# A change to a kernel

A Trainium2 kernel in raw Bass. Each change is traced through the code before it is run; then its result is given, and at the end why.

## The inputs

From the reference program:

~~~python
D_MODEL = 1024
BATCH = 1
SEQ = 1024
DEPTH = 1
DEC_BATCH = 1
DEC_SEQ = 32
PAST_LEN = 1024
CHUNK = 64
Q_BLOCK = 128
HEAD_DIM = 64
FOX_HEADS = 8
DSA_HEADS = 8
DSA_KV_HEADS = 2
IDX_HEADS = 4
IDX_DIM = 64
IDX_TOPK_MAX = 256
ROPE_THETA = 500000.0
ROT_DIM = HEAD_DIM // 4
FOX_WIDTH = FOX_HEADS * HEAD_DIM
DSA_WIDTH = DSA_HEADS * HEAD_DIM
DSA_KV_WIDTH = DSA_KV_HEADS * HEAD_DIM
MIX_WIDTH = FOX_WIDTH + DSA_WIDTH
D_FF = -(-8 * D_MODEL // (3 * 256)) * 256
ALPHA = (2 * DEPTH) ** 0.25
BETA = (8 * DEPTH) ** -0.25
LN_EPS = 1e-5
FORGET_BIAS_INIT = 3.0
IN_SIZES = (FOX_WIDTH, FOX_WIDTH, FOX_WIDTH, FOX_HEADS,
            DSA_WIDTH, DSA_KV_WIDTH, DSA_KV_WIDTH, IDX_HEADS * IDX_DIM, IDX_DIM, IDX_HEADS)
IN_WIDTH = sum(IN_SIZES)
IN_VALUE_PARTS = (2, 6)
kernel_name = "fox_dsa_hybrid_stream_step"
_drawn_inputs = setup_inputs
def setup_inputs(seed: int = 0) -> dict:
    key = jax.random.key(seed)
    ks = jax.random.split(key, 20)
    f32 = jnp.float32
    n = lambda k, s: jax.random.normal(k, s, f32)
    x_prompt = n(ks[0], (BATCH, SEQ, D_MODEL))
    x_sample = n(ks[1], (DEC_BATCH, DEC_SEQ, D_MODEL))
    cache_fox_k = n(ks[2], (DEPTH, DEC_BATCH, PAST_LEN, FOX_HEADS, HEAD_DIM))
    cache_fox_v = n(ks[3], (DEPTH, DEC_BATCH, PAST_LEN, FOX_HEADS, HEAD_DIM)) * BETA
    cache_fox_logf = jax.nn.log_sigmoid(FORGET_BIAS_INIT + n(ks[4], (DEPTH, DEC_BATCH, PAST_LEN, FOX_HEADS)))
    cache_dsa_k = n(ks[5], (DEPTH, DEC_BATCH, PAST_LEN, DSA_KV_HEADS, HEAD_DIM))
    cache_dsa_v = n(ks[6], (DEPTH, DEC_BATCH, PAST_LEN, DSA_KV_HEADS, HEAD_DIM)) * BETA
    cache_idx_k = n(ks[7], (DEPTH, DEC_BATCH, PAST_LEN, IDX_DIM))
    col_scale = jnp.concatenate([jnp.full((sz,), BETA if i in IN_VALUE_PARTS else 1.0, f32)
                                 for i, sz in enumerate(IN_SIZES)])
    w_in = n(ks[8], (DEPTH, D_MODEL, IN_WIDTH)) * D_MODEL ** -0.5 * col_scale
    b_forget = FORGET_BIAS_INIT + 0.5 * n(ks[9], (DEPTH, FOX_HEADS))
    w_out = n(ks[10], (DEPTH, MIX_WIDTH, D_MODEL)) * MIX_WIDTH ** -0.5 * BETA
    ln1_g = 1.0 + 0.05 * n(ks[11], (DEPTH, D_MODEL))
    ln1_b = 0.02 * n(ks[12], (DEPTH, D_MODEL))
    w_gate = n(ks[13], (DEPTH, D_MODEL, D_FF)) * D_MODEL ** -0.5
    w_up = n(ks[14], (DEPTH, D_MODEL, D_FF)) * D_MODEL ** -0.5 * BETA
    w_down = n(ks[15], (DEPTH, D_FF, D_MODEL)) * D_FF ** -0.5 * BETA
    ln2_g = 1.0 + 0.05 * n(ks[16], (DEPTH, D_MODEL))
    ln2_b = 0.02 * n(ks[17], (DEPTH, D_MODEL))
    return {"x_prompt": x_prompt, "x_sample": x_sample,
            "cache_fox_k": cache_fox_k, "cache_fox_v": cache_fox_v, "cache_fox_logf": cache_fox_logf,
            "cache_dsa_k": cache_dsa_k, "cache_dsa_v": cache_dsa_v, "cache_idx_k": cache_idx_k,
            "w_in": w_in, "b_forget": b_forget, "w_out": w_out, "ln1_g": ln1_g, "ln1_b": ln1_b,
            "w_gate": w_gate, "w_up": w_up, "w_down": w_down, "ln2_g": ln2_g, "ln2_b": ln2_b}
def setup_inputs(seed=0):
    import zlib
    import numpy as np
    out = dict(_drawn_inputs(seed))
    spreads = {}
    factors = {'cache_fox_k': 2.694,
     'cache_fox_logf': 8.0,
     'cache_dsa_k': 3.407,
     'cache_idx_k': 3.069,
     'ln1_b': 2.841,
     'ln2_b': 2.88}
    for name, (base, spread) in spreads.items():
        noise = np.random.default_rng([zlib.crc32(name.encode()), seed]).standard_normal(out[name].shape)
        drawn = base * np.exp(spread * noise) if base else spread * noise
        out[name] = __import__('jax').numpy.asarray(drawn.astype(out[name].dtype))
    for name, factor in factors.items():
        out[name] = (out[name] * factor).astype(out[name].dtype)
    return out
~~~

## The kernel

This version passes the check below. Parts that the changes do not touch are left out, as marked.

~~~python
import concourse.bass as bass
from concourse import mybir
F32 = mybir.dt.float32
F32R = mybir.dt.float32r
BF16 = mybir.dt.bfloat16
FP16 = mybir.dt.float16
I32 = mybir.dt.int32
I8 = mybir.dt.int8
I16 = mybir.dt.int16
U16 = mybir.dt.uint16
ALU = mybir.AluOpType
ACT = mybir.ActivationFunctionType
P = 128
D = 1024
KD = D // P
SEQ, NEW, PAST = 1024, 32, 1024
ROWS = SEQ + NEW
# ... lines 18 to 26 left out
D_FF = -(-8 * D // (3 * 256)) * 256
# ... lines 28 to 50 left out
NSEG = len(SEG)
# ... lines 52 to 58 left out
def f32(ap):
    return ap.bitcast(F32)
class Places:
    def __init__(self, nc, start, end):
        self.nc, self.at, self.end = nc, start, end
# ... lines 64 to 71 left out
def build(nc, d):
# ... lines 73 to 101 left out
    c["loaded"] = [nc.alloc_semaphore(f"loaded{i}") for i in range(NT + 1)]
    c["loaded_at"] = [0] * (NT + 1)
    d["down_a"] = nc.dram_tensor("down_a", (7, NB, P, 4 * P), F32, kind="Internal").ap()
    d["down_w"] = nc.dram_tensor("down_w", (4, NB, P, 4 * P), F32, kind="Internal").ap()
    d["kept"] = nc.dram_tensor("kept_rows", (4, P, D), F32, kind="Internal").ap()
# ... lines 107 to 113 stand in the diff
    dsa(nc, d, c)
    c["loaded_at"] = [x + (48, 48, 48, 32, 32, 16, 16, 16, 16)[i] for i, x in enumerate(c["loaded_at"])]
    mix_and_ffn(nc, d, c)
IX = (IDX_H + 1) * HD
# ... lines 118 to 121 left out
          ("fk", [(C_FK, 256)], True), ("fk", [(C_FK + 256, 256)], True),
          ("fq", [(C_FQ, 256)], True), ("fq", [(C_FQ + 256, 256)], True)]
NG = len(GROUPS)
FK = [g[0] for g in GROUPS].index("fk")
# ... lines 126 to 131 stand in the diff
for _g, (_name, _, _tr) in enumerate(GROUPS):
    if _tr:
        UNITS += [(_g, _m, _c) for _m in range(2) for _c in range(NCH)]
    else:
# ... lines 136 to 141 left out
def stack_even(sp, c, c_, to):
    lower, upper, cols = slice(0, HD), slice(HD, P), slice(0, SEQ)
# ... lines 144 to 146 left out
    for part in (lower, upper):
        sp.dma_start(f32(k_hi[part, cols]), f32(c["kT_hi"][lower, c_, cols])).then_inc(c["stacked_even"], 16)
        sp.dma_start(f32(k_lo[part, cols]), f32(c["kT_lo"][lower, c_, cols])).then_inc(c["stacked_even"], 16)
def stack_odd(sp, c, c_):
    lower, upper, cols = slice(0, HD), slice(HD, P), slice(0, SEQ)
    for to, of in (("qT_hi", "qT_lo"), ("kT_hi", "kT_hi"), ("kT_lo", "kT_lo")):
        sp.dma_start(f32(c[to][lower, c_, cols]), f32(c[of][upper, c_, cols])).then_inc(c["stacked_odd"], 16)
def project(nc, d, c):
    from contextlib import ExitStack
    with ExitStack() as ctx:
        def sem(name):
            return ctx.enter_context(nc.semaphore(name))
        tr, rest, end = c["t_region"], c["rest"], c["end"]
        pl = Places(nc, rest, end)
        x_hi = pl("x_hi", [P, KD, ROWS], F32R)
        x_lo = pl("x_lo", [P, KD, ROWS], F32R)
        first = Places(nc, pl.at, pl.at + 4 * KD * 256)
# ... lines 164 to 176 left out
        x_raw = a("x_raw", [P, KD, ROWS], F32)
# ... lines 178 to 187 left out
        w0_raw = b("w0_raw", [P, KD, width(0)], F32)
        w0_hi = b("w0_hi", [P, KD, width(0)], F32R)
        w0_lo = b("w0_lo", [P, KD, width(0)], F32R)
# ... lines 191 to 204 left out
        want = pl("want", [P, NSEG], F32)
# ... lines 206 to 209 left out
        most = pl("most", [P, NSEG], F32)
# ... lines 211 to 215 left out
        pj = ctx.enter_context(nc.psum_tensor("pj", [P, 2, 512], F32))
        pi = ctx.enter_context(nc.psum_tensor("pi", [P, 6 * 512], F32))
        allowed, lowered, offset = (pi[:, c0:c0 + NSEG] for c0 in (1024, 1032, 1040))
        x_loaded, loaded_at = c["loaded"], c["loaded_at"]
        x_hi_done, x_lo_done = sem("x_hi_done"), sem("x_lo_done")
        w0_loaded, w_loaded, w_hi_done, w_lo_done = sem("w0_loaded"), sem("w_loaded"), sem("w_hi_done"), sem("w_lo_done")
# ... lines 222 to 230 left out
        step = sem("step")
# ... lines 232 to 239 left out
        x_rows = d["xT"].rearrange("(k p) n -> k p n", p=P)
# ... lines 241 to 261 left out
        def ranks(j):
# ... lines 263 to 265 left out
            return pi[0:SEG[j][2], at:at + SEG[j][3]]
        def junk(j):
            rows, L = SEG[j][2:]
            if j == NSEG - 1:
                return key_buf[0:rows, :].bitcast(I8)[:, 3072:3072 + L]
            return pi[0:rows, 0:L]
        def marks(i, j):
            at = i * 896
# ... lines 274 to 284 stand in the diff
            return 16 * sum(len(GROUPS[i][1]) for i in range(1, g + 1))
        def stage_value(i):
            return sum({"dkv": 32, "fq": 0}.get(GROUPS[UNITS[STAGED[j]][0]][0], 16)
                       for j in range(i % NSTAGE, i + 1, NSTAGE))
# ... lines 289 to 293 left out
        def ready_in_slot(u):
            k = u - AFTER[0]
            rows = sum(not GROUPS[UNITS[v][0]][2] for v in AFTER)
            return (4 * min(k, rows) + 5 * max(0, k - rows) + 4) // 3
        IDX = [(j, h) for j in range(NSEG) for h in range(IDX_H)]
        last = OF_GROUP[1][IX_GAP]
        BEFORE, BETWEEN = range(last), last
# ... lines 301 to 304 left out
        def _(sp):
            def load_w(g):
                if g >= 2:
                    sp.wait_ge(w_hi_done, g)
                    sp.wait_ge(w_lo_done, g)
                at = 0
                for c0, n in GROUPS[g][1]:
                    sp.dma_start(weights(g)[0][:, :, at:at + n], w_cols[:, :, c0:c0 + n])\
                        .then_inc(w_loaded, 16)
                    at += n
            (c0, n0), (c1, n1) = GROUPS[0][1]
# ... lines 316 to 327 stand in the diff
            for g in range(NG):
                name = GROUPS[g][0]
                if g + 2 < NG:
                    load_w(g + 2)
# ... lines 332 to 384 left out
        def _(act):
            def split_w(g):
# ... lines 387 to 391 left out
                nc.scalar.copy(hi[:, :, 0:n], raw[:, :, 0:n]).then_inc(w_hi_done, 1)
            def copy_out(u):
# ... lines 394 to 420 left out
                nc.scalar.copy(dst, bank(u, rows, n)).then_inc(unit_out, 1)
            def index_hi():
                for t, r0, rows in TILES:
                    act.wait_ge(i_tr, t + 1)
                    src = pi[:, (t % 6) * 512:(t % 6) * 512 + 3 * P].rearrange("p (a r) -> p a r", a=3)
                    nc.scalar.copy(iT_hi[:, :, r0:r0 + rows], src[:, :, 0:rows]).then_inc(i_hi, 1)
            def planes(j):
# ... lines 428 to 430 left out
                nc.scalar.copy(hi_plane(j), halves.bitcast(I16)[:, 1:2 * L:2])
                nc.scalar.copy(lo_plane(j), halves.bitcast(U16)[:, 0:2 * L:2]).then_inc(planes_done, 1)
            def index_relu():
# ... lines 434 to 437 left out
                for n, (j, h) in enumerate(IDX):
# ... lines 439 to 443 left out
                    nc.scalar.activation(relu[n % 2][0:rows, 0:L], pi[0:rows, o:o + L], ACT.Relu)\
                        .then_inc(i_relu, 1)
                    if n in PIECES[PARTS - 1::PARTS]:
                        take(FILLERS[n // PARTS])
# ... lines 448 to 462 stand in the diff
                    split_w(g + 1)
                copy_out(u)
            for u in BEFORE:
# ... lines 466 to 473 left out
            def count(plane, j, bias, into):
# ... lines 475 to 477 left out
                rows, col = SEG[j][2], slice(COL[j], COL[j] + 1)
# ... lines 479 to 511 left out
        def _(pool):
# ... lines 513 to 527 left out
            def split_w(g):
# ... lines 529 to 531 left out
                nc.gpsimd.tensor_tensor(lo[:, :, 0:n], raw[:, :, 0:n], f32(hi[:, :, 0:n]), ALU.subtract)\
                    .then_inc(w_lo_done, 1)
# ... lines 534 to 585 left out
        def _(pe):
            def unit(u, ks=range(KD)):
                g, t, ch = UNITS[u]
                n = width(g)
                _, hi, lo = weights(g)
                if ks[0] == 0:
                    if u and u == OF_GROUP[g][0]:
                        pe.wait_ge(w_lo_done, g + 1)
                    if before_in_bank(u) is not None:
                        pe.wait_ge(unit_out, before_in_bank(u) + 1)
# ... lines 596 to 603 stand in the diff
                        pairs = [(hi[:, k, cols], x_hi[:, k, rows]), (hi[:, k, cols], x_lo[:, k, rows]),
                                 (lo[:, k, cols], x_hi[:, k, rows])]
                    else:
                        _, r0, nr = TILES[t]
                        out = bank(u, nr, n)
                        xh, xl = x_hi[:, k, r0:r0 + nr], x_lo[:, k, r0:r0 + nr]
                        pairs = [(xh, hi[:, k, 0:n]), (xh, lo[:, k, 0:n]), (xl, hi[:, k, 0:n])]
                    for i, (l, r) in enumerate(pairs):
                        mm = nc.tensor.matmul(out, l, r, start=(k == 0 and i == 0), stop=(k == KD - 1 and i == 2))
                if ks[-1] == KD - 1:
                    mm.then_inc(unit_done, 1)
            def index_transposes():
                pe.wait_ge(consts, 5)
                for t, r0, rows in TILES:
# ... lines 618 to 621 left out
                    for a_ in range(3):
                        mm = nc.tensor.transpose(pi[:, o + a_ * P:o + a_ * P + rows],
                                                 ix_row[0:rows, t, a_ * P:(a_ + 1) * P], ident[0:rows, 0:rows])
                    mm.then_inc(i_tr, 1)
            def index_scores():
# ... lines 627 to 629 left out
                for n, (j, h) in enumerate(IDX):
# ... lines 631 to 634 left out
                    part, q = slice(HD * (h % 2), HD * (h % 2) + HD), h // 2
                    if t < NT:
                        qs = slice(t * P, t * P + P)
                        for k0 in range(0, L, 512):
                            ks = slice(k0, min(L, k0 + 512))
                            out = pi[:, o + ks.start:o + ks.stop]
# ... lines 641 to 643 left out
                    else:
                        for k0 in range(0, PAST, 512):
                            nc.tensor.matmul(pi[0:NEW, o + k0:o + k0 + 512], iT_new[part, q, :],
                                             past_ik[part, k0:k0 + 512], start=True, stop=True)
                        mm = nc.tensor.matmul(pi[0:NEW, o + PAST:o + KEYS_S], iT_new[part, q, :],
                                              iT_new[part, 2, :], start=True, stop=True)
# ... lines 650 to 659 stand in the diff
            index_scores()
            for u in AFTER[:-1]:
                unit(u)
            pe.wait_ge(ranked, 1)
            pe.wait_ge(logf_done, 1)
            for t, r0, rows in TILES:
                mm = nc.tensor.transpose(pi[0:FOX_H, r0:r0 + rows], c["logf"][0:rows, t, :], ident[0:rows, 0:rows])
            mm.then_inc(lfT_done, 1)
            unit(AFTER[-1])
            pe.wait_ge(unit_out, AFTER[-2] + 1)
            idle_products(nc, 16, bank(AFTER[-2], P, TC), x_hi[:, 0, 0:P], x_hi[:, 0, 0:TC])
        @block.vector
        def _(dve):
            def key_of(j):
# ... lines 674 to 677 left out
                did(nc.vector.tensor_scalar(k, bits, 31, 2 ** 31 - 1, ALU.arith_shift_right, ALU.bitwise_and))
                settled()
                nc.vector.tensor_tensor(k, k, bits, ALU.bitwise_xor).then_inc(key_done, 1)
            n = [0]
            def did(ins):
                n[0] += 1
# ... lines 684 to 696 stand in the diff
            dve.wait_ge(small_loaded, 48)
            dve.wait_ge(unit_out, OF_GROUP[0][-1] + 1)
            did(nc.vector.tensor_tensor(zf[:, :, :], iwff[:, :, IDX_H:IDX_H + FOX_H],
# ... lines 700 to 703 left out
            for t, r0, rows in TILES:
                dve.wait_ge(i_hi, t + 1)
                src = pi[:, (t % 6) * 512:(t % 6) * 512 + 3 * P].rearrange("p (a r) -> p a r", a=3)
                nc.vector.tensor_tensor(iT_lo[:, :, r0:r0 + rows], src[:, :, 0:rows],
                                        f32(iT_hi[:, :, r0:r0 + rows]), ALU.subtract).then_inc(i_lo, 1)
# ... lines 709 to 712 left out
            nc.vector.scalar_tensor_tensor(c["logf"][:, :, :], zf[:, :, :], 0.0, lz[:, :, :], ALU.min,
                                           ALU.subtract).then_inc(logf_done, 1)
# ... lines 715 to 733 left out
            def count(op, plane, j, against, into=cnt):
                if len(counted) >= 2:
                    dve.wait_ge(step, counted[-2])
                nc.vector.tensor_scalar(marks(len(counted) % 2, j), plane(j), one(j, against), 0.0, op, ALU.add,
                                        accum_out=one(j, into)).then_inc(step, 1)
                n[0] += 1
                counted.append(n[0])
            def reach(p, r, part, last):
                cols = SETS[part]
                dve.wait_ge(act_counted, counts_by(p, r, part))
                dve.wait_ge(step, last)
# ... lines 745 to 750 left out
            def move(p, r, part):
                cols, b = SETS[part], 2.0 ** (BITS - 1 - r)
                dve.wait_ge(step, n[0])
# ... lines 754 to 814 left out
            for j0 in range(0, NSEG, 2):
# ... lines 816 to 820 left out
                for s in range(5):
                    for i, j in enumerate(pair):
                        rows, L = SEG[j][2:]
                        e, r, w = flags(j % 2, j), ranks(j), want[0:rows, j:j + 1]
                        if s == 0:
                            if j >= 2:
                                dve.wait_ge(step, n[0] - 1 - i)
                            did(nc.vector.tensor_scalar(e, side(j), 0.0, None, ALU.is_equal))
                            continue
                        dve.wait_ge(step, n[0] - (len(pair) - 1))
                        if s == 1:
                            if j == 3:
                                dve.wait_ge(w_lo_done, NG)
# ... lines 834 to 849 left out
            nc.vector.tensor_tensor_scan(bias_new[:, :], ones[:, 0:NEW], pi[0:FOX_H, SEQ:ROWS], 0.0, ALU.mult,
                                         ALU.subtract).then_inc(c_done, 1)
# ... lines 852 to 863 left out
        for i, it in enumerate(items):
# ... lines 865 to 870 left out
        return min(it.i for it in self.items if self.parts[part][0][0] < it.keys)
class Piece:
    def __init__(self, batch, part, at):
        self.batch, self.part, self.at = batch, part, at
        self.items = batch.items[batch.first_item(part):]
        self.cols = slice(at * P, (at + len(self.items)) * P)
# ... lines 877 to 886 left out
        for batch, part in parts:
            self.pieces.append(Piece(batch, part, sum(len(x.items) for x in self.pieces)))
        self.cols = slice(0, sum(len(x.items) for x in self.pieces) * P)
# ... lines 890 to 893 left out
        self.step, self.weighted, self.logits, self.joined = None, [], [], []
def one_by_one(batches):
    return [[(batch, part)] for batch in batches for part in range(len(batch.parts))]
def plan(batches, parts_of_steps, ahead):
# ... lines 898 to 900 left out
        batch.first, batch.last = own[0], own[-1]
# ... lines 902 to 914 left out
    before = list(reversed(batches[0].items))
    items = before + [it for slot in slots for it in slot.logits]
    for n, it in enumerate(items):
        it.n = n
        it.opens_area = all(o.batch is not it.batch for o in items[:n])
        it.small = it.batch.b % 2 == 1 and not it.sample
        it.after = [o for o in items[:n] if o.sample or it.sample or o.small == it.small][-1:]
        if it.sample:
            it.after = items[max(0, n - 2):n]
    did = 0
    for it in before:
        did += 1
        it.biased = did
# ... lines 928 to 931 left out
        for it in slot.logits:
# ... lines 933 to 952 left out
        after = batches[batch.b + 2]
# ... lines 954 to 970 left out
def attention(nc, ctx, pl, exps, scales, c, tag, batches, parts_of_steps, ahead, source, loads, pe_first, act_first, dve_first, logits, bias,
              sample_values, sample_cols, places, out_sample, sp_beside=None, act_beside=None, pool_beside=None,
              dve_beside=None, pe_between=None, act_between=None, dve_between=None, spread=False, idle=(0, 0, 0)):
    def sem(name):
        return ctx.enter_context(nc.semaphore(f"{tag}_{name}"))
    ident = c["ident"]
    steps, slots, before, items = plan(batches, parts_of_steps, ahead)
    spread = before[1::2] if spread else []
    if spread:
        for n, it in enumerate(before):
# ... lines 981 to 1008 left out
        at = 1024 if it.small else 0
# ... lines 1010 to 1086 left out
        for it in before:
# ... lines 1088 to 1138 left out
        for it in before:
# ... lines 1140 to 1162 left out
    def _(pool):
        scaled = [0]
        def values(g):
            i = groups.index(g)
            if scaled[0]:
                pool.wait_ge(normed, scaled[0])
            if i >= 2:
                pool.wait_ge(pv_done, batches[closes[groups[i - 2]]].last.k + 1)
            v = source(pool, g)
            nc.gpsimd.tensor_copy(v_parts[g % 2][:, :, 0:HD], v).then_inc(v_hi_done, 1)
            pool.wait_ge(v_hi_done, i + 1)
            nc.gpsimd.tensor_tensor(v_parts[g % 2][:, :, HD:2 * HD], v, f32(v_parts[g % 2][:, :, 0:HD]),
                                    ALU.subtract).then_inc(v_lo_done, 1)
# ... lines 1176 to 1195 left out
    def _(dve):
# ... lines 1197 to 1221 left out
        for it in before:
# ... lines 1223 to 1225 left out
        for slot in slots:
            for batch in slot.joined:
                if batch.sample:
                    finish(batch)
                else:
                    dve.wait_ge(tail_done, batch.b + 1)
                    for out, view, _ in places(batch):
                        last = nc.vector.tensor_tensor(out, view(sums(batch)[0:HD, :]), out, ALU.add)
# ... lines 1234 to 1239 left out
            if x and not x.sample:
# ... lines 1241 to 1248 left out
                nc.vector.tensor_tensor(eT_lo[s][:, x.cols], pt[:, x.k % TR_BANKS, x.cols], f32(eT_hi[s][:, x.cols]),
                                        ALU.subtract).then_inc(freed, 1)
            if dve_beside:
                dve_beside(dve, slot, 1)
def fox(nc, d, c):
    from contextlib import ExitStack
    with ExitStack() as ctx:
        def sem(name):
            return ctx.enter_context(nc.semaphore(name))
# ... lines 1258 to 1379 left out
        def dve_first(dve):
# ... lines 1381 to 1385 left out
            for a in range(4):
                for r in range(2):
                    part = slice(r * HD, (r + 1) * HD)
                    col = ((2 * a + r) % 4) * NEW
                    last = nc.vector.tensor_tensor(q_diag[part, a, col:col + NEW], f32(qT_hi[part, a, SEQ:ROWS]),
# ... lines 1391 to 1455 left out
        cols = slice(g * HD, (g + 1) * HD)
# ... lines 1457 to 1461 left out
        _, r0, rows = TILES[t]
        sp.dma_start(c["q_row"][0:rows, t, :], d["dq"][r0:r0 + rows, :]).then_inc(c["loaded"][t], 16)
def dsa(nc, d, c):
    from contextlib import ExitStack
    with ExitStack() as ctx:
        def sem(name):
            return ctx.enter_context(nc.semaphore(name))
# ... lines 1469 to 1494 left out
        q_loaded, loaded_at = c["loaded"], c["loaded_at"]
# ... lines 1496 to 1526 left out
        def transpose_q(pe, n):
            t = Q_ORDER[n]
            rows, q = TILES[t][2], q_bank(n)
            pe.wait_ge(q_loaded[t], loaded_at[t] + 16)
# ... lines 1531 to 1574 left out
        def round_k(act, i):
            x, cols = k_views(i)
            act.wait_ge(k_tr, i + 1)
            nc.scalar.copy(kT_hi[:, 0:2, cols], x).then_inc(k_hi, 1)
# ... lines 1579 to 1599 left out
        def lower_k(dve, i):
            x, cols = k_views(i)
            dve.wait_ge(k_hi, i + 1)
            nc.vector.tensor_tensor(kT_lo[:, 0:2, cols], x, f32(kT_hi[:, 0:2, cols]), ALU.subtract).then_inc(k_lo, 1)
        def lower_q(dve, n):
# ... lines 1605 to 1610 left out
            for r in range(2):
                part, other = slice(r * HD, (r + 1) * HD), slice((1 - r) * HD, (2 - r) * HD)
                if t < NT:
                    last = nc.vector.scalar_tensor_tensor(qT[other, r::2, cols], q[part, :, :], SCALE,
# ... lines 1615 to 1688 left out
        last = batches[2 * NT - 1]
# ... lines 1690 to 1699 left out
        def act_beside(act, slot):
# ... lines 1701 to 1704 left out
            for k in W_ACT.get(n, ()):
                act.wait_ge(w_loaded[k % W_RAW], w_at[k % W_RAW] + 16 * (k // W_RAW + 1))
                nc.scalar.copy(w_hi[:, k, :], w_raw[k % W_RAW][:, :]).then_inc(wo_hi_done, 1)
            if n == M_FIRST:
                act.wait_ge(S["sems"]["pv_done"], batches[NT - 1].last.k + 1)
                act.wait_ge(S["sems"]["normed"], 2 * (both + 1))
                nc.scalar.copy(mT_hi[:, :, :], mT[:, :, first_cols]).then_inc(m_hi, 1)
# ... lines 1712 to 1727 left out
class Norm:
# ... lines 1729 to 1735 left out
        self.step, self.var_done, self.rstd_done = self.signals = signals
# ... lines 1737 to 1740 left out
    def settled(self, dve, ins):
        self.n += 1
        ins.then_inc(self.step, 1)
        dve.wait_ge(self.step, self.step_at())
# ... lines 1745 to 1751 left out
    def half(self, t, h):
        ins = self.nc.vector.bn_stats(self.stats[:, t, 6 * h:6 * h + 6], self.y[:, t, 512 * h:512 * h + 512])
        self.n += 1
        ins.then_inc(self.step, 1)
    def gather(self, dve, t):
        dve.wait_ge(self.step, self.step_at())
# ... lines 1758 to 1783 left out
def mix_out(nc, d, c, sem, pp, t_rows):
# ... lines 1785 to 1805 left out
    py = pp[:, 4:8, :].rearrange("p b n -> p (b n)")
    x_loaded, x_at = c["loaded"][5:7], c["loaded_at"][5:7]
    w_lo_done, m_hi, m_lo = c["wo_lo_done"], c["mT_hi_done"], c["mT_lo_done"]
# ... lines 1809 to 1813 left out
    def sync(sp):
        def load_x(p):
# ... lines 1816 to 1818 left out
            if p == 2:
                sp.wait_ge(x_loaded[0], x_at[0] + 32)
            sp.dma_start(x_row[p % 2][:, :], d["x"][r0:r0 + rows, :]).then_inc(x_loaded[p % 2], 16)
# ... lines 1822 to 1825 left out
        sp.wait_ge(x_loaded[0], x_at[0] + 16)
        sp.dma_start(rows_out[0:NEW, NT, :], d["x"][SEQ:ROWS, :]).then_inc(x_loaded[0], 16)
        for p in range(2, NT):
            load_x(p)
    def tensor(pe, before_last, within_last):
        for p in range(NT):
# ... lines 1832 to 1838 left out
            for half in range(2):
                cols = slice(512 * half, 512 * half + 512)
                out = py[:, 1024 * (p % 2) + 512 * half:1024 * (p % 2) + 512 * half + 512]
                for k in range(KD):
                    if p == 0 and half == 0:
                        pe.wait_ge(w_lo_done, k + 1)
# ... lines 1845 to 1865 left out
    def scalar(act):
        def mix_hi(p):
# ... lines 1868 to 1873 left out
            nc.scalar.copy(high[:, :, 0:rows], mT[:, :, r0:r0 + rows]).then_inc(m_hi, 1)
        mix_hi(1)
        act.wait_ge(tr_done, 1)
        nc.scalar.copy(mT[:, :, SEQ:ROWS], pt).then_inc(s_copied, 1)
        for p in range(2, NT):
# ... lines 1879 to 1881 left out
            if p == SAMPLE_AT + 1:
                act.wait_ge(product, SAMPLE_AT + 1)
                nc.scalar.copy(s_lower[:, :], ys[NEW:2 * NEW, :]).then_inc(s_copied, 1)
# ... lines 1885 to 1905 left out
    def vector(dve, beside):
        for n, p in enumerate(order_of_places):
            rows, t = TILES[MIX_ORDER[p]][2], MIX_ORDER[p]
            if p == NT:
                y = rows_out[0:NEW, NT, :]
                dve.wait_ge(x_loaded[0], x_at[0] + 32)
# ... lines 1912 to 1916 left out
            else:
# ... lines 1918 to 1922 left out
                dve.wait_ge(x_loaded[p % 2], x_at[p % 2] + 16 * (p // 2 + 1 + (p % 2 == 0 and p > 0)))
# ... lines 1924 to 1930 left out
NB = D_FF // (2 * P)
# ... lines 1932 to 1939 left out
S_OUT = 2 * NB + 3
# ... lines 1941 to 1946 left out
DOWN = [("A11", "B11", 0), ("A12", "B21", 0), ("S2", "T2", 4), ("S1", "T1", 0), ("S4", "B22", 0), ("S3", "T3", 4), ("A22", "T4", 0)]
A_AT = {"A11": 0, "A12": 1, "A22": 2, "S1": 3, "S2": 4, "S3": 5, "S4": 6}
W_AT = {"T1": 0, "T3": 1, "T4": 2, "T2": 3}
OPENS = [True, False, True, True, False, False, True]
# ... lines 1951 to 1961 stand in the diff
    return s + 1 - sum(1 for p in range(2, 7) if p * NB + NB - 1 < s)
def added_at(p, i, k):
    return sum(4 * len(ADDED[x]) for x in range(p)) + i * len(ADDED[p]) + k + 1
# ... lines 1965 to 1970 left out
S_HIGHS = {"first": ["B12", "B22 kept", "B11", "B21"], "T1": ["T1"], "T2": ["T2"], "rest": ["T3", "T4", "B22"]}
EARLY = [("S", "first"), ("B11", 0), ("B11", 1), ("B11", 2), ("B21", 0)]
# ... lines 1973 to 1986 left out
def copied(name, j, part=None):
# ... lines 1988 to 2000 left out
def mix_and_ffn(nc, d, c):
    from contextlib import ExitStack
    with ExitStack() as ctx:
        def sem(name):
            return ctx.enter_context(nc.semaphore(name))
# ... lines 2006 to 2012 left out
        first = -(-nc.sbuf_base // 64) * 64
# ... lines 2014 to 2037 left out
        for name, at in (("T1", [gated_at + j * 2 * D for j in range(4)]),
                         ("T2", [c["x_row0_at"], c["x_row0_at"] + 2 * D, c["ln1_gain_at"], c["ln1_gain_at"] + 2 * D])):
# ... lines 2040 to 2056 left out
        at = Places(nc, gated_at, spare_at)
# ... lines 2058 to 2068 left out
        w_mixed, w_hi_done, w_lo_done, product_done = sem("w_mixed"), sem("w_hi_done"), sem("w_lo_done"), sem("product_done")
# ... lines 2070 to 2073 left out
        (t_loaded, t_stored, s_stored), (t_loaded_at, t_stored_at, s_stored_at) = c["loaded"][6:9], c["loaded_at"][6:9]
# ... lines 2075 to 2084 left out
        NM = 2 * NB
# ... lines 2086 to 2114 left out
        def _(sp):
            def load(m):
                if m >= 2:
                    sp.wait_ge(w_lo_done, NQ * (m - 1))
# ... lines 2119 to 2131 left out
            def load_t(n):
# ... lines 2133 to 2137 left out
                for f in range(2):
                    rows = d["w_down"][(2 * b + f) * P:(2 * b + f + 1) * P, :].rearrange("p (h n) -> p h n", h=2)
                    sp.dma_start(t_parts[n % 2][:, 2 * f:2 * f + 2, :], rows[:, :, at:at + 2 * P]).then_inc(t_loaded, 16)
# ... lines 2141 to 2147 left out
            def load_step(s):
                p, b = s // NB, s % NB
                left, right, _ = DOWN[p]
                if s >= RAWS:
                    sp.wait_ge(lo_done, s - RAWS + 1)
                else:
                    sp.wait_ge(*[(w_lo_done, NP - NQ), (product_done, NP - NQ + 3), (w_lo_done, NP), (product_done, NP - NQ + 6)][s])
                if left[0] == "S":
                    sp.wait_ge(s_stored, s_stored_at + 16 * (b + 1))
                else:
                    sp.wait_ge(a_stored, 48 * (b + 1))
                raw, loaded = raws[s % RAWS], raw_loaded[s % RAWS]
                sp.dma_start(raw[:, 0:4 * P], d["down_a"][A_AT[left], b]).then_inc(loaded, 16)
                if wide(s):
                    f = 2 * b + p
                    sp.dma_start(raw[:, 4 * P:12 * P], d["w_down"][f * P:(f + 1) * P, :]).then_inc(loaded, 16)
                elif right == "B22":
                    f = 2 * b + 1
                    sp.dma_start(raw[:, 4 * P:8 * P], d["w_down"][f * P:(f + 1) * P, 512:D]).then_inc(loaded, 16)
                else:
                    sp.wait_ge(t_stored, t_stored_at + 32 * (b + 1))
                    sp.dma_start(raw[:, 4 * P:8 * P], d["down_w"][W_AT[right], b]).then_inc(loaded, 16)
# ... lines 2170 to 2175 left out
            sp.wait_ge(h_tr, transposed("T4", 3))
            load(1)
            sp.dma_start(d["kept"].rearrange("t p n -> p t n"), y[:, 4:NT, :]).then_inc(rows_moved, 16)
            for m in range(NM):
# ... lines 2180 to 2185 stand in the diff
                    load_t(n)
                if m + 2 < NM:
                    load(m + 2)
# ... lines 2189 to 2195 stand in the diff
            store_a(NB - 1)
            load_step(6)
            store_s(NB - 1)
            load_step(7)
            for s in range(8, STEPS):
                load_step(s)
# ... lines 2202 to 2211 left out
            for i, t in enumerate(LN_ROUND[1][2:]):
                for half in range(2):
                    sp.wait_ge(shifted_done, 2 * i + half + 1)
                    cols = slice(512 * half, 512 * half + 512)
# ... lines 2216 to 2218 left out
        def _(pe):
# ... lines 2220 to 2261 left out
            pe.wait_ge(w_lo_done, 1)
# ... lines 2263 to 2272 left out
            pe.wait_ge(w_lo_done, 2)
# ... lines 2274 to 2280 left out
            pe.wait_ge(w_lo_done, 3)
# ... lines 2282 to 2285 left out
            pe.wait_ge(w_lo_done, 4)
# ... lines 2287 to 2293 left out
            pe.wait_ge(w_lo_done, 5)
# ... lines 2295 to 2302 left out
            pe.wait_ge(w_lo_done, 6)
            pe.wait_ge(h_lo, lowered_at("T4", 3))
            products(5, 5).then_inc(product_done, 1)
            pe.wait_ge(w_lo_done, 7)
            pe.wait_ge(c22_done, 1)
            products(6, 6).then_inc(product_done, 1)
            for m in range(1, NM):
                for q in range(NQ):
                    n = m * NQ + q
                    pe.wait_ge(w_lo_done, n + 1)
# ... lines 2313 to 2333 left out
            def before_tile(p, i):
                if p == 0:
                    pe.wait_ge(*((c11_done, NB) if i < 2 else (u3_done, NM)))
                elif p == 1:
                    pe.wait_ge(added, added_at(0, i, 2))
                elif p == 2:
                    pe.wait_ge(*((c12_done, NM) if i < 2 else (sample_out, 3)))
# ... lines 2341 to 2357 left out
            def sample_product(s):
# ... lines 2359 to 2361 left out
                if s == 0:
                    pe.wait_ge(c21_done, NM)
# ... lines 2364 to 2372 left out
            for p in range(7):
                first, late = p * NB, (p + 1) * NB - TILE_BY_TILE[p]
# ... lines 2375 to 2389 left out
        def _(act):
            def split(n):
# ... lines 2392 to 2403 left out
                nc.scalar.copy(w_hi[n % 2][:, :, :], weight(m, name)).then_inc(w_hi_done, 1)
# ... lines 2405 to 2416 left out
            def highs(name, j):
# ... lines 2418 to 2420 left out
                nc.scalar.copy(cols_of(j)(hi[name]), bank_area(name, j)).then_inc(h_hi, 1)
            def sample_highs(part):
                if part == "first":
                    act.wait_ge(h_tr, transposed("S", "first"))
                    nc.scalar.copy(s_sum("T4"), s_block("B12")).then_inc(h_hi, 1)
                    nc.scalar.copy(s_sum("B22"), s_block("B22")).then_inc(h_hi, 1)
                    for of in ("B11", "B21"):
                        nc.scalar.copy(s_cols(hi[of]), s_block(of)).then_inc(h_hi, 1)
# ... lines 2429 to 2431 left out
                for name in S_HIGHS[part]:
                    nc.scalar.copy(s_cols(hi[name]), s_sum(name)).then_inc(h_hi, 1)
            def keep_p1(m):
# ... lines 2435 to 2437 left out
                nc.scalar.copy(two(p1[:, :]), area("X")).then_inc(p1_copied, 1)
# ... lines 2439 to 2485 left out
            def split_step(s):
# ... lines 2487 to 2492 left out
                elif before % NB == NB - 1 and not wide(before):
                    act.wait_ge(tile_done, 4 * (before // NB + 1))
                else:
                    act.wait_ge(use_done, uses_up_to(before))
                nc.scalar.copy(hs[:, 0:n], raws[s % RAWS][:, 0:n]).then_inc(hi_done, 1)
            for s in range(STEPS):
# ... lines 2499 to 2501 left out
                elif s == 3:
                    act.wait_ge(s_kept, NB)
                    act.wait_ge(c12_done, NM)
                    nc.scalar.copy(a_pair[:, :, 0:NEW], a_s[:, :, :]).then_inc(pair_hi, 1)
                elif s == S_OUT:
                    act.wait_ge(use_done, 2 * NB)
                    act.wait_ge(c12_done, NM)
# ... lines 2509 to 2515 left out
        def _(pool):
            mix_gpsimd(pool)
            def split(n):
# ... lines 2519 to 2522 left out
                nc.gpsimd.tensor_tensor(w_lo[n % 2][:, :, :], weight(m, SCHEME[q][0]), f32(w_hi[n % 2][:, :, :]),
                                        ALU.subtract).then_inc(w_lo_done, 1)
# ... lines 2525 to 2530 left out
            def differences(name, j):
# ... lines 2532 to 2543 left out
                nc.gpsimd.tensor_tensor(t_rows[name][j][:, :], left[:, :], right[:, :], ALU.subtract).then_inc(rows_made, 1)
# ... lines 2545 to 2587 left out
        def _(dve):
            def mix_weights(m, names):
                dve.wait_ge(w_loaded[m % 2], w_at[m % 2] + 16 * (m // 2 + 1))
                for name in names:
                    if m >= 1:
                        dve.wait_ge(w_lo_done, NQ * (m - 1) + at_of(m - 1, Q_OF[name]) + 1)
# ... lines 2594 to 2598 left out
            def lower_step(s):
                n = 12 * P if wide(s) else 8 * P
                _, hs, ls = slots[s % SLOTS]
                dve.wait_ge(hi_done, s + 1)
                nc.vector.tensor_tensor(ls[:, 0:n], raws[s % RAWS][:, 0:n], f32(hs[:, 0:n]), ALU.subtract).then_inc(lo_done, 1)
            def sum_activations(b):
                dve.wait_ge(times_up, 3 * (b + 1))
                dve.wait_ge(c11_done, b + 1)
                if b == NB - 1:
                    dve.wait_ge(w_lo_done, NP)
# ... lines 2609 to 2612 left out
                def part(i):
                    return s_parts[b == NB - 1][:, i - 1, :].rearrange("p (c n) -> p c n", c=2)
                a11, a12, a21, a22 = (prompt(of_gated(x)) for x in ("C11", "C21", "C12", "C22"))
                for i, (out, left, right, op) in enumerate(((part(1), a21, a22, ALU.add), (part(3), a11, a21, ALU.subtract),
                                                            (part(2), part(1), a11, ALU.subtract),
                                                            (part(4), a12, part(2), ALU.subtract))):
                    if i >= 2:
# ... lines 2620 to 2626 stand in the diff
                        dve.wait_ge(t_summed, 4 * n + i)
                    nc.vector.tensor_tensor(out, left, right, ALU.subtract).then_inc(t_summed, 1)
            def lows(name, j):
                if name == "S":
                    return sample_lows(j)
                dve.wait_ge(h_hi, copied(name, j))
                nc.vector.tensor_tensor(cols_of(j)(lo[name]), bank_area(name, j), f32(cols_of(j)(hi[name])), ALU.subtract)\
                    .then_inc(h_lo, 1)
            def sample_lows(part):
                dve.wait_ge(h_hi, copied("S", part))
                if part == "first":
                    for name, left, right in (("T1", s_sum("T4"), s_block("B11")), ("T2", s_sum("B22"), s_sum("T1")),
# ... lines 2639 to 2643 left out
                        nc.vector.tensor_tensor(s_sum(name), left, right, ALU.subtract).then_inc(t_made, 1)
                    for of in ("B11", "B21"):
                        last = nc.vector.tensor_tensor(s_cols(lo[of]), s_block(of), f32(s_cols(hi[of])), ALU.subtract)
                else:
                    for name in S_HIGHS[part]:
                        last = nc.vector.tensor_tensor(s_cols(lo[name]), s_sum(name), f32(s_cols(hi[name])), ALU.subtract)
# ... lines 2650 to 2670 left out
            for m in range(NM):
# ... lines 2672 to 2679 left out
                if m and m + 1 < NM:
# ... lines 2681 to 2692 left out
                for x in T_OF.get(m, ())[:1]:
                    sum_weights(x)
                if m == NM - 1:
                    lower_step(0)
                dve.wait_ge(product_done, n + 6)
                if up:
# ... lines 2699 to 2710 stand in the diff
                nc.vector.tensor_tensor(two(other[:, :] if up else of_gated("C12")), area("Z"), two(u2[:, :]), ALU.add)\
                    .then_inc(c12_done, 1)
            def add(p, i):
                dve.wait_ge(tile_done, 4 * p + i + 1)
                if p == 0:
                    dve.wait_ge(rows_moved, 48)
                for k, (t0, half) in enumerate(ADDED[p]):
                    o, new = y[:, t0 + i, 512 * half:512 * half + 512], pp[:, DOWN[p][2] + i, :]
                    before = added_before(p, (t0, half))
                    if before is None:
                        ins = nc.vector.scalar_tensor_tensor(o, o, ALPHA, new, ALU.mult, ALU.add)
                    else:
                        dve.wait_ge(added, added_at(before, i, ADDED[before].index((t0, half))))
                        ins = nc.vector.tensor_tensor(o, o, new, ALU.subtract if p == 6 else ALU.add)
# ... lines 2725 to 2728 left out
            def add_samples():
                o = y[0:NEW, NT, :].rearrange("p (h n) -> p h n", h=2)
                dve.wait_ge(use_done, 2 * NB)
# ... lines 2732 to 2830 left out
~~~

## The check

Each version is built for the chip and then run in the instruction-level simulator with its race detector on. The run must end, and the outputs must be finite and agree with the reference within bounds. A version can fail by a data race, a semaphore race, a deadlock, NaN or inf, wrong values, a read of memory that it has not written, or a refusal by the build. The simulator fills memory that was never written with NaN and refuses most reads of bytes that still belong to an earlier tile.

## Change 1, to the kernel above

~~~diff
--- before.py
+++ after.py
@@ -107,7 +107,7 @@
     for name in ("stacked_even", "stacked_odd", "kb_loaded0", "c_done", "bias_stored", "lf_loaded"):
         c[name] = nc.alloc_semaphore("fox_" + name)
     project(nc, d, c)
-    c["loaded_at"] = [x + 32 * (k < KD) for k, x in enumerate(c["loaded_at"])]
+    c["loaded_at"] = [x + 48 * (k < KD) for k, x in enumerate(c["loaded_at"])]
     for name in ("dsa_k_loaded", "wo_hi_done", "wo_lo_done", "mT_hi_done", "mT_lo_done"):
         c[name] = nc.alloc_semaphore(name)
     fox(nc, d, c)
@@ -126,6 +126,7 @@
 PARTS = 8
 IX_GAP = 3
 TOGETHER = 4
+X_PARTS = [slice(0, TOGETHER * P), slice(TOGETHER * P, ROWS)]
 def width(g):
     return sum(n for _, n in GROUPS[g][1])
 UNITS = []
@@ -274,11 +275,12 @@
             return key_buf[0:SEG[j][2], :].bitcast(BF16)[:, at:at + SEG[j][3]]
         def bank_number(u):
             if u < AFTER[0]:
-                return u if u < TOGETHER else u % 2
+                return u if u < 2 * TOGETHER else u % 2
             return (0, 2, 3, 4, 1)[(u - AFTER[0]) % 5]
         def bank(u, rows, n):
             b = bank_number(u)
-            return pj[0:rows, b, 0:n] if b < 2 else pi[0:rows, 512 * (b + 1):512 * (b + 1) + n]
+            at = 512 * ((b + 1) % 6)
+            return pj[0:rows, b, 0:n] if b < 2 else pi[0:rows, at:at + n]
         def before_in_bank(u):
             return max((v for v in range(u) if bank_number(v) == bank_number(u)), default=None)
         def loads_of(g):
@@ -316,12 +318,15 @@
             sp.dma_start(w0_raw[:, :, n0:n0 + n1], w_cols[:, :, c1:c1 + n1]).then_inc(w0_loaded, 16)
             for k in range(KD):
                 sp.dma_start(w0_raw[:, k, 0:n0], w_cols[:, k, c0:c0 + n0]).then_inc(x_loaded[k], 16)
-                sp.dma_start(x_raw[:, k, :], x_rows[k]).then_inc(x_loaded[k], 16)
+                sp.dma_start(x_raw[:, k, X_PARTS[0]], x_rows[k][:, X_PARTS[0]]).then_inc(x_loaded[k], 16)
+            for k in range(KD):
+                sp.wait_ge(x_hi_done, k + 1)
+                sp.dma_start(x_raw[:, k, X_PARTS[1]], x_rows[k][:, X_PARTS[1]]).then_inc(x_loaded[k], 16)
             sp.dma_start(cos[:, :, :], d["cos"]).then_inc(small_loaded, 16)
             sp.dma_start(sin[:, :, :], d["sin"]).then_inc(small_loaded, 16)
             sp.dma_start(bf[:, :], d["b_forget"].partition_broadcast(P)).then_inc(small_loaded, 16)
             load_w(1)
-            sp.wait_ge(x_lo_done, KD)
+            sp.wait_ge(x_lo_done, 2 * KD)
             for r in range(2):
                 sp.dma_start(past_ik[r * HD:(r + 1) * HD, :], d["past_ikT"]).then_inc(past_loaded, 16)
             n_out = 0
@@ -448,15 +453,20 @@
                     if h == 1 and j >= 1:
                         planes(j - 1)
                 planes(NSEG - 1)
+            act.wait_ge(step, 1)
+            nc.scalar.copy(most[:, 0:1], want[:, 0:1])
             act.wait_ge(w0_loaded, 16)
             for k in range(KD):
                 act.wait_ge(x_loaded[k], loaded_at[k] + 32)
                 last = nc.scalar.copy(w0_hi[:, k, :], w0_raw[:, k, :])
                 if k == KD - 1:
                     last.then_inc(w_hi_done, 1)
-                nc.scalar.copy(x_hi[:, k, :], x_raw[:, k, :]).then_inc(x_hi_done, 1)
+                nc.scalar.copy(x_hi[:, k, X_PARTS[0]], x_raw[:, k, X_PARTS[0]]).then_inc(x_hi_done, 1)
+            for k in range(KD):
+                act.wait_ge(x_loaded[k], loaded_at[k] + 48)
+                nc.scalar.copy(x_hi[:, k, X_PARTS[1]], x_raw[:, k, X_PARTS[1]]).then_inc(x_hi_done, 1)
             split_w(1)
-            act.wait_ge(x_lo_done, KD)
+            act.wait_ge(x_lo_done, 2 * KD)
             def take(u):
                 g = UNITS[u][0]
                 if u == OF_GROUP[g][0] and 1 <= g < NG - 1:
@@ -596,8 +606,8 @@
                     if bank_number(u) >= 2 and u >= AFTER[0]:
                         pe.wait_ge(i_relu, len(IDX))
                 for k in ks:
-                    if u == 0:
-                        pe.wait_ge(x_lo_done, k + 1)
+                    if u in (0, TOGETHER):
+                        pe.wait_ge(x_lo_done, u // TOGETHER * KD + k + 1)
                     if GROUPS[g][2]:
                         out = bank(u, P, TC)
                         cols, rows = slice(t * P, (t + 1) * P), slice(ch * TC, (ch + 1) * TC)
@@ -650,10 +660,11 @@
                     mm.then_inc(i_qk, 1)
                     if n in PIECES:
                         unit(FILLERS[n // PARTS], range(KD)[n % PARTS * KD // PARTS:(n % PARTS + 1) * KD // PARTS])
-            for k in range(KD):
-                for u in range(TOGETHER):
-                    unit(u, (k,))
-            for u in BEFORE[TOGETHER:]:
+            for first in (0, TOGETHER):
+                for k in range(KD):
+                    for u in range(first, first + TOGETHER):
+                        unit(u, (k,))
+            for u in BEFORE[2 * TOGETHER:]:
                 unit(u)
             index_transposes()
             unit(BETWEEN)
@@ -684,13 +695,17 @@
                 ins.then_inc(step, 1)
             def settled():
                 dve.wait_ge(step, n[0])
-            for k in range(KD):
-                dve.wait_ge(x_hi_done, k + 1)
-                last = nc.vector.tensor_tensor(w0_lo[:, k, :], w0_raw[:, k, :], f32(w0_hi[:, k, :]), ALU.subtract)
-                if k == KD - 1:
-                    last.then_inc(w_lo_done, 1)
-                nc.vector.tensor_tensor(x_lo[:, k, :], x_raw[:, k, :], f32(x_hi[:, k, :]), ALU.subtract)\
-                    .then_inc(x_lo_done, 1)
+            did(nc.vector.memset(want[:, 0:1], 0.0))
+            for part in range(2):
+                for k in range(KD):
+                    dve.wait_ge(x_hi_done, part * KD + k + 1)
+                    if part == 0:
+                        last = nc.vector.tensor_tensor(w0_lo[:, k, :], w0_raw[:, k, :], f32(w0_hi[:, k, :]), ALU.subtract)
+                        if k == KD - 1:
+                            last.then_inc(w_lo_done, 1)
+                    cols = X_PARTS[part]
+                    nc.vector.tensor_tensor(x_lo[:, k, cols], x_raw[:, k, cols], f32(x_hi[:, k, cols]), ALU.subtract)\
+                        .then_inc(x_lo_done, 1)
             dve.wait_ge(consts, 2)
             for j in range(4):
                 did(nc.vector.tensor_copy(c["causal_s16"][j * NEW:(j + 1) * NEW, :], c["causal16"][0:NEW, 0:NEW]))
@@ -1951,11 +1966,8 @@
 TILE_BY_TILE = [4, 0, 0, 3, 0, 0, LATE]
 ADDED = [[(0, 1), (4, 0), (4, 1)], [(0, 0)], [(0, 1)], [(4, 1)], [(0, 1)], [(4, 0), (4, 1)], [(4, 0)]]
 STEPS = 7 * NB
-T_TWICE = (5, 9, 13, 17)
-T_OF = {}
-for _m in range(3, 2 * NB - 1):
-    _n = sum(len(x) for x in T_OF.values())
-    T_OF[_m] = range(_n, _n + 1 + (_m in T_TWICE))
+T_OF = {m: (m - 2,) for m in range(2, 2 * NB - 2)}
+T_OF[2 * NB - 2], T_OF[2 * NB - 1] = (2 * NB - 4, 2 * NB - 3), (2 * NB - 2, 2 * NB - 1)
 def wide(s):
     return s < 2 * NB
 def uses_up_to(s):
@@ -2180,6 +2192,8 @@
                 if m % 2 == 0 and m:
                     store_a(m // 2 - 1)
                     store_s(m // 2 - 1)
+                if m == NM - 1:
+                    load_step(0)
                 for n in T_OF.get(m, ()):
                     store_t(n)
                 for n in T_OF.get(m + 1, ()):
@@ -2189,7 +2203,6 @@
             sp.wait_ge(s_stored, s_stored_at + 16 * (NB - 1))
             sp.dma_start(y[:, 6:NT, :], d["kept"][2:4].rearrange("t p n -> p t n")).then_inc(rows_moved, 16)
             sp.wait_ge(t_stored, t_stored_at + 16 * NM)
-            load_step(0)
             sp.dma_start(y[:, 4:6, :], d["kept"][0:2].rearrange("t p n -> p t n")).then_inc(rows_moved, 16)
             for s in range(1, 6):
                 load_step(s)
@@ -2620,7 +2633,7 @@
                         dve.wait_ge(s_summed, 4 * b + 2 * i - 3)
                     nc.vector.tensor_tensor(out, left, right, op).then_inc(s_summed, 1)
             def sum_weights(n):
-                dve.wait_ge(t_loaded, t_loaded_at + 32 * (n + 1))
+                dve.wait_ge(t_loaded, t_loaded_at + 32 * (next(x[-1] for x in T_OF.values() if n in x) + 1))
                 b11, b12, b21, b22 = (t_parts[n % 2][:, i, :] for i in range(4))
                 for i, (out, left, right) in enumerate(((b11, b12, b11), (b12, b22, b12), (b22, b22, b11), (b21, b22, b21))):
                     if i >= 2:
@@ -2699,12 +2712,12 @@
                     dve.wait_ge(times_up, 3 * b + 1)
                 nc.vector.tensor_tensor(two(other[:, :] if up else of_gated("C21")), two(u3[:, :]), area("V"), ALU.subtract)\
                     .then_inc(c21_done, 1)
-                if m == NM - 1:
-                    lower_step(1)
                 if m + 1 < NM:
                     mix_weights(m + 1, ("S4",) if m else ("S1", "S2", "S3", "S4"))
                 for x in T_OF.get(m, ())[1:]:
                     sum_weights(x)
+                if m == NM - 1:
+                    lower_step(1)
                 dve.wait_ge(product_done, n + 7)
                 if up:
                     dve.wait_ge(times_up, 3 * b + 2)
~~~

### Trace

1. Hunks in order.
- `loaded_at`: 48 instead of 32 for the first KD semaphores.
- `X_PARTS`: columns 0:512 and 512:1056 of x.
- `bank_number` and `bank`: units 0..7 get eight banks; the `pi` column is `512 * ((b + 1) % 6)`.
- SP: each x row block arrives as two DMAs, the second gated by `x_hi_done`; the `x_lo_done` wait becomes 16.
- ACT: a copy `want` to `most` after `step` 1; the x_hi copies in two parts; the `x_lo_done` wait becomes 16.
- PE: `x_lo_done` waited in units 0 and 4; two groups of four units run k by k.
- DVE: a memset of `want[:, 0:1]`; the low parts in two passes.
- `T_OF` remade; `T_TWICE` gone.
- SP: `load_step(0)` moves into the trip m = NM-1.
- DVE: a larger `t_loaded` wait in `sum_weights`; `lower_step(1)` moves below the late `sum_weights`.

2. Load semaphores. `x_loaded[k]` gets 16 from w0, 16 from part 0 and 16 from part 1. Can part 1 help meet ACT's wait for 32? Part 1 of k is issued after `sp.wait_ge(x_hi_done, k + 1)`, and that increment sits on an ACT copy behind the wait for 32. So both earlier DMAs have landed first. The Trainium skill's DMA page says that only the full count means all data landed; 32 and 48 are full counts here. The total is 48, and the `build` line adds 48 for k < 8. Index 8 gets nothing in `project`, as before. The count agrees.

3. Order among SP, ACT and DVE. SP issues eight part 0 pairs, then waits on `x_hi_done` 1..8, which ACT gives from part 0 alone. ACT then needs `x_loaded` 48, which SP has by then issued. DVE waits on `x_hi_done` 1..16: trip 0 on 1, the last of part 0 on 8, the first of part 1 on 9, the last on 16. It gives `x_lo_done` 1..16. `split_w(1)` on ACT needs `load_w(1)`, which SP issues after `x_hi_done` 8. No cycle. `past_ik` waits for all 16. Both printed waits for all of x were raised; any further wait on `x_lo_done` in the left-out Pool lines is not visible.

4. Data of units 0..7. Unit 0 waits on `x_lo_done` k + 1, that is 1..8; unit 4 on `KD + k + 1`, that is 9..16. If group 0 walks the tiles in order, units 0..3 read columns 0:512 and units 4..7 read 512:1024, matching `X_PARTS`. The line that makes the row units is left out; every printed `for` loop directly over `TILES` walks it in order. Units 1..3 follow unit 0 on the PE queue. `w0_lo[:, k]` is written on DVE ahead of part 0's `x_lo`, whose increment PE has waited for. The sample tile and later groups come after unit 4, so after all sixteen.

5. Banks. b = 0, 1 are in `pj`; b = 2, 3, 4 give `pi` columns 1536, 2048, 2560; b = 5, 6, 7 give 0, 512, 1024. These are eight distinct banks, each holding one accumulation group opened by `start` at k = 0. The PSUM page's danger of two open groups in one bank does not arise. Unit completion stays 0..3, then 4..7, so `unit_done` still counts in unit order.

6. Can the index transposes overwrite units 5..7 in `pi`? With nine row units in group 0, `last` is 12, so PE runs units 8..11 first. Unit 8 is bank 0 and waits on `unit_out` 1; unit 9 on 2; unit 10 has unit 8 before it in bank 0 and waits on `unit_out` 9. ACT copies in order, so units 0..8 are out of PSUM before the transposes start. Closed by `pe.wait_ge(unit_out, before_in_bank(u) + 1)`. The `AFTER` units in banks 2, 3, 4 find units 2, 3, 4 or later ones and wait for them.

7. `allowed`, `lowered` and `offset` lie at `pi` 1024..1048, in unit 7's bank. Score matmuls of the sample segment reach `o + KEYS_S`, 1056 columns from o, and the transposes use that bank at t = 2 and t = 8. Values held there must therefore be written after both, well behind unit 7's copy, unless a left-out writer is early.

8. Warm-up copy. DVE's memset writes `want[:, 0:1]` on 128 partitions with `step` 1; ACT waits on 1, reads it and writes `most[:, 0:1]`. The bytes are written before the read. Later DVE writes to either follow the wait on `x_hi_done`, whose copy is behind this one in ACT's FIFO. The extra `did` moves `n[0]` by one; the printed DVE waits on `step` use `n[0]` or values taken from it. Does Pool write `want` early, or does `want` share bytes with a staging buffer? In the DVE ranking loop `w` is taken beside `e` and `r`, which suggests DVE makes it; the `Places` lines between are left out, so this stays a small risk.

9. `T_OF`. D_FF is 2816, NB = 11, NM = 22. m = 2..19 takes n = 0..17, m = 20 takes 18, 19, and m = 21 takes 20, 21: 22 in all, matching `16 * NM`. SP trips: m = 1 loads 0; m = 2 stores 0 and loads 1; m = 19 stores 17 and loads 18, 19; m = 20 stores 18, 19 and loads 20, 21; m = 21 stores 20, 21.

10. `t_loaded`. Loads 18 and 19 are in flight together and share a semaphore. `sum_weights(18)` and `(19)` both wait for 32 * 20; 20 and 21 for 32 * 22. For single loads, load n + 1 follows the store of n, which needs the sum of n, so 32 * (n + 1) is unambiguous. Does waiting for load 19 before sum 18 lock? Load 19 reuses slot 1, so it needs at most store 17, already issued. Load 21 needs store 19, hence sum 19 in DVE's m = 20, before DVE reaches m = 21. No lock. The reuse wait inside `load_t` is left out; two stores before a load also occurred before the change.

11. `load_step(0)` earlier. It waits on `w_lo_done` 147 and `a_stored` 48, neither needing trip 21's stores. Could `raws[0]` overlap `t_parts`, which are now still live? `t_parts` hold 2 * 4 * 256 * 4 = 8192 bytes, just the size of `y[:, 4:6]`, whose reload still follows `t_stored` 16 * NM. The 8 KiB of activation sums likewise fit `y[:, 6:NT]`, gated by `s_stored`. That leaves raw weight storage as the area its own wait guards; the placement lines are left out.

12. The tail. DVE m = 21: `sum_weights(20)`, `lower_step(0)`, c21, `sum_weights(21)`, `lower_step(1)`, c12. `load_step(0)` is ahead of `store_t(20)`, so `lower_step(0)` does not wait on later sums. `load_step(1)` waits for all stores, hence for sum 21; sum 21 precedes `lower_step(1)` on DVE. With the old order this would lock; the move opens it. ACT's `split_step` loop is printed after its weight splits, so waiting there for step 1 does not hold back product 153, which c21 needs.

13. First T load in trip 1 instead of 2: the `kept` store from `y[:, 4:NT]` is issued before the loop; `load_t`'s wait for it is left out, and an explicit one there would hold at either trip.

14. No printed line yields a fault. The riskiest access is units 5..7 in `pi`, closed by unit 10's wait on `unit_out` 9. Next is the early `load_step(0)`, closed by its own wait and the sizes. Remaining doubt is over left-out placements of `want`, `most` and `raws[0]`, and unseen waits on `x_lo_done` or `step`. The forecast is a pass.

Verdict before the run: it passes the check (chance of passing: 75 in 100).

### Result

The version passed the check.

## Why change 1 passed

A near version failed with a semaphore race:

~~~text
SemaphoreRace: DVE (I-18257) waits for semaphore $106 loaded6 >= 800, which can be met by SP (I-9492) (incremented it to 784), SP (I-9493) (incremented it to 800) and also by SP (I-9495) (incremented it to 816), SP (I-9496) (incremented it to 832): on hardware the wait may pass after either.
~~~

From that version to this one:

~~~diff
--- before.py
+++ after.py
@@ -2193,4 +2193,6 @@
                     store_a(m // 2 - 1)
                     store_s(m // 2 - 1)
+                if m == NM - 1:
+                    load_step(0)
                 for n in T_OF.get(m, ()):
                     store_t(n)
@@ -2201,5 +2203,4 @@
             sp.wait_ge(s_stored, s_stored_at + 16 * (NB - 1))
             sp.dma_start(y[:, 6:NT, :], d["kept"][2:4].rearrange("t p n -> p t n")).then_inc(rows_moved, 16)
-            load_step(0)
             sp.wait_ge(t_stored, t_stored_at + 16 * NM)
             sp.dma_start(y[:, 4:6, :], d["kept"][0:2].rearrange("t p n -> p t n")).then_inc(rows_moved, 16)
@@ -2633,5 +2634,5 @@
                     nc.vector.tensor_tensor(out, left, right, op).then_inc(s_summed, 1)
             def sum_weights(n):
-                dve.wait_ge(t_loaded, t_loaded_at + 32 * (n + 1))
+                dve.wait_ge(t_loaded, t_loaded_at + 32 * (next(x[-1] for x in T_OF.values() if n in x) + 1))
                 b11, b12, b21, b22 = (t_parts[n % 2][:, i, :] for i in range(4))
                 for i, (out, left, right) in enumerate(((b11, b12, b11), (b12, b22, b12), (b22, b22, b11), (b21, b22, b21))):
@@ -2712,10 +2713,10 @@
                 nc.vector.tensor_tensor(two(other[:, :] if up else of_gated("C21")), two(u3[:, :]), area("V"), ALU.subtract)\
                     .then_inc(c21_done, 1)
-                if m == NM - 1:
-                    lower_step(1)
                 if m + 1 < NM:
                     mix_weights(m + 1, ("S4",) if m else ("S1", "S2", "S3", "S4"))
                 for x in T_OF.get(m, ())[1:]:
                     sum_weights(x)
+                if m == NM - 1:
+                    lower_step(1)
                 dve.wait_ge(product_done, n + 7)
                 if up:
~~~

The easiest place to break is the doubled tail of `T_OF`: m = 20 takes n = 18, 19 and m = 21 takes 20, 21. SP then runs `load_t(18)` and `load_t(19)` in one trip, and 20 and 21 in the next, all incrementing `t_loaded`.

The near version waited on `t_loaded_at + 32 * (n + 1)`. Its message shows `loaded6 >= 800` reachable through increments to 784 and 800, and also by those to 816 and 832: two loads of 32 in flight on one semaphore. It is likely the first load of a doubled pair; which pair depends on `t_loaded_at`, whose value is not printed. Doubling alone does not explain the report: the old `T_OF` had doubled trips too (`T_TWICE`), under the same wait, and that version passed; the printed text does not show why those were not flagged.

This version waits for `next(x[-1] for x in T_OF.values() if n in x) + 1` loads: 20 for n = 18 and 19, 22 for n = 20 and 21. Only the complete pair meets those counts. Single loads stay unambiguous because trip m runs `store_t(m - 2)` before `load_t(m - 1)`, and a store follows its sum.

The rule comes from the message, and the Trainium skill's DMA page agrees: two DMAs in flight sharing a semaphore can meet an early count. Waiting for load 19 before sum 18 does not lock, since slot 1's reuse needs only store 17.

The trace in hindsight. The forecast was right. Step 10 decided it: it named the shared semaphore, recounted 20 and 22 loads, and checked the slots for a lock. Step 9's trips recount correctly, and step 12's late order holds.



Steps 7, 8, 11 and 13 leaned on left-out lines: early writers at `pi` 1024, the writers of `want`, the placement of `raws` and of the sums, and `load_t`'s own wait. Step 4 took the order of group 0's units as a likely reading, and step 6 its nine units. The pass settles these doubts for the simulator only; it settles nothing about the chip.

To carry over. When a change lets two DMAs be in flight on one semaphore, a wait is sound if it counts to the end of the in-flight set, or if each increment it leaves out is ordered after the wait or after the increments it counts; check also that the later load does not itself need the earlier load's consumer.
